# A change to a kernel

A Trainium2 kernel in raw Bass. Each change is traced through the code before it is run; then its result is given, and at the end why.

## The inputs

From the reference program:

~~~python
D_MODEL = 1024
BATCH = 1
SEQ = 1024
DEPTH = 1
LRU_WIDTH = 5 * D_MODEL // 4
LRU_BLOCKS = 16
LRU_BLOCK = LRU_WIDTH // LRU_BLOCKS
CONV_WIDTH = 4
LRU_C = 8.0
RW_HEAD = 64
RW_WIDTH = D_MODEL
RW_HEADS = RW_WIDTH // RW_HEAD
RW_DECAY_LORA = 64
RW_AAA_LORA = 64
RW_MV_LORA = 32
RW_GATE_LORA = 160
RW_LN_EPS = 64e-5
ATT_HEAD = 64
ATT_HEADS = D_MODEL // ATT_HEAD
ATT_KV_HEADS = ATT_HEADS // 4
ATT_GROUP = ATT_HEADS // ATT_KV_HEADS
ATT_WIDTH = ATT_HEADS * ATT_HEAD
KV_WIDTH = ATT_KV_HEADS * ATT_HEAD
WINDOW = 128
BLOCK = 128
D_FF = -(-8 * D_MODEL // (3 * 256)) * 256
N_BRANCH = 3
RMS_EPS = 1e-6
QK_EPS = 1e-6
NEG_INF = -1e30
RW_SIZES = (RW_WIDTH, RW_WIDTH, RW_WIDTH, RW_DECAY_LORA, RW_AAA_LORA, RW_GATE_LORA)
RW_COLS = sum(RW_SIZES)
RW_POINTS = tuple(int(v) for v in np.cumsum(RW_SIZES)[:-1])
IN_SIZES = (LRU_WIDTH, LRU_WIDTH, RW_COLS, ATT_WIDTH, KV_WIDTH, KV_WIDTH, N_BRANCH * D_MODEL)
IN_COLS = sum(IN_SIZES)
~~~

The reference program's inputs, by name, type and shape:

~~~text
x: float32 [1, 1024, 1024]
c: float32 [1, 1024]
w_ada: float32 [1, 1024, 6144]
b_ada: float32 [1, 6144]
w_in: float32 [1, 1024, 10528]
conv_w: float32 [1, 4, 1280]
conv_b: float32 [1, 1280]
lru_wa: float32 [1, 16, 80, 80]
lru_ba: float32 [1, 1280]
lru_wx: float32 [1, 16, 80, 80]
lru_bx: float32 [1, 1280]
lru_lambda: float32 [1, 1280]
w_lru_o: float32 [1, 1280, 1024]
rw_mu: float32 [1, 3360]
rw_w0: float32 [1, 1024]
rw_w2: float32 [1, 64, 1024]
rw_a0: float32 [1, 1024]
rw_a2: float32 [1, 64, 1024]
rw_g2: float32 [1, 160, 1024]
rw_kk: float32 [1, 1024]
rw_ka: float32 [1, 1024]
rw_rk: float32 [1, 1024]
rw_ln_w: float32 [1, 1024]
rw_ln_b: float32 [1, 1024]
rw_v0: float32 [0, 1024]
rw_v1: float32 [0, 1024, 32]
rw_v2: float32 [0, 32, 1024]
w_rw_o: float32 [1, 1024, 1024]
q_gain: float32 [1, 64]
k_gain: float32 [1, 64]
sinks: float32 [1, 16]
w_att_o: float32 [1, 1024, 1024]
w_out: float32 [1, 1024, 1024]
w_ffn_in: float32 [1, 1024, 5632]
w_ffn_out: float32 [1, 2816, 1024]
~~~

## The kernel

This version passes the check below. Parts that the changes do not touch are left out, as marked.

~~~python
import math
from contextlib import ExitStack
import numpy as np
import concourse.bass as bass
from concourse import mybir
F32 = mybir.dt.float32
F32R = mybir.dt.float32r
I32 = mybir.dt.int32
ALU = mybir.AluOpType
ACT = mybir.ActivationFunctionType
AX = mybir.AxisListType
P = 128
T = 1024
D = 1024
KT = D // P
# ... lines 16 to 23 left out
CHUNK = 64
CHUNKS = T // CHUNK
LEVELS = int(math.log2(CHUNK))
# ... lines 27 to 36 left out
PR_MU_WA, PR_MU_G0, PR_MU_G1, PR_ROWS = 80, 81, 82, 83
LP_CW, LP_CB, LP_BA, LP_BX, LP_LAM, LP_ROWS = 0, 40, 50, 60, 70, 80
LRU_ORDER = [("x", 0), ("x", 1), ("y", 0), ("x", 2), ("y", 1), ("x", 3), ("y", 2), ("x", 4), ("y", 3), ("y", 4)]
LRU_AT = {key: c for c, key in enumerate(LRU_ORDER)}
MOD_SH1, MOD_SC1, MOD_G1, MOD_SH2, MOD_SC2, MOD_G2, MOD_N = range(0, 56, 8)
C_ID, C_BD, C_ONE, C_ATT, C_AM, C_E2, C_RST, C_LV = 0, 128, 256, 384, 896, 1024, 1088, 2112
C_N = C_LV + 2 * LEVELS * CHUNK
# ... lines 44 to 54 left out
def constants():
    c = np.zeros((P, C_N), np.float32)
# ... lines 57 to 64 left out
    r, k = r % CHUNK, np.arange(CHUNK)[None, :]
    c[:, C_AM:C_AM + CHUNK] = k > r
    c[:, C_AM + CHUNK:C_AM + 2 * CHUNK] = k >= r
    c[:, C_E2:C_E2 + CHUNK] = k == r
    c[:, C_RST:C_RST + T] = np.arange(T)[None, :] % CHUNK != 0
    for lv in range(LEVELS):
        s = 2 ** lv
        at = C_LV + 2 * lv * CHUNK
        c[:, at:at + CHUNK] = (r // s % 2 == 1) & (k // s == r // s - 1)
        c[:, at + CHUNK:at + 2 * CHUNK] = (k // s % 2 == 1) & (r // s == k // s - 1)
# ... lines 75 to 91 left out
        self.before = i * PER[name] + at
        self.loads = i * (PER[name] // 2) + at // 2 - STREAM_START // 2
def build(nc, a, out):
    ctx = ExitStack()
    with ctx:
# ... lines 97 to 100 left out
        def dram(name, rows):
            return nc.dram_tensor(name, (rows, T), F32, kind="Internal").ap()
        y_a, y_b, y_c, gates = dram("y_a", LRU_W), dram("y_b", RW_W), dram("y_c", D), dram("gates_sig", 3 * D)
        x_hi = sb("x_hi", [P, KT, T], F32R)
        x_lo = sb("x_lo", [P, KT, T], F32R)
# ... lines 106 to 108 left out
        hid_hi = sb("hid_hi", [P, 2, T], F32R)
        hid_lo = sb("hid_lo", [P, 2, T], F32R)
        keep = sb("keep", [P, C_KEEP])
        rw_par = sb("rw_par", [P, P])
# ... lines 113 to 116 left out
        arena = sb("arena", [P, ARENA])
# ... lines 118 to 157 left out
        h_pe, h_tmp, h_hi, h_lo = made_by("pe", "xnT_done"), made_by("dve", "h_ready"), made_by("act", "h_high"), made_by("dve", "h_low")
# ... lines 159 to 162 left out
        def upto(n):
            return max(n, 0) + 1 if isinstance(n, int) else n + 1
# ... lines 165 to 167 left out
        def load_block(sp, blk, src, width):
            n = src.shape[1] * width
            dst = w_raw[:, blk.slot, 0:n].rearrange("p (k m) -> p k m", m=width)
            sp.wait_ge(s_wsplit, upto(blk.before - 1))
            wait_alone(sp)
            sp.dma_start(dst, src).then_inc(s_w[blk.slot], 16)
        def split_block(pool, blk, n):
# ... lines 175 to 180 left out
            nc.gpsimd.tensor_tensor(lo, raw, hi.bitcast(F32), ALU.subtract).then_inc(s_wsplit, 1)
        def three_passes(dst, w, x, first, last):
            (wh, wl), (xh, xl) = w, x
            n = len(dst)
            for m, (wp, xp) in enumerate(((wh, xh), (wh, xl), (wl, xh))):
                for h in range(n):
                    ins = nc.tensor.matmul(dst[h], wp, xp[h], start=first and m == 0, stop=last and m == 2)
            return ins
        def dense(pe, blk, width=P, tiles=KT, first=0, ready=None, after=None):
            pe.wait_ge(s_wsplit, upto(blk.before + 1))
            dst = [ps[0:width, 2 * blk.slot + h, :] for h in range(2)]
            for k in range(tiles):
# ... lines 193 to 195 left out
                w = [t[:, blk.slot, k * width:(k + 1) * width] for t in (w_hi, w_lo)]
                x = [[t[:, first + k, h * 512:(h + 1) * 512] for h in range(2)] for t in (x_hi, x_lo)]
                ins = three_passes(dst, w, x, k == 0, k == tiles - 1)
# ... lines 199 to 204 left out
        st0 = carve([("row_rw", P), ("row_lru", P), ("row_mod", P), ("xs", 8 * D), ("tmp", 2 * T), ("acc", 2 * 1024),
# ... lines 206 to 219 left out
        def load_parameters(act):
            for src, dst in (("rw_w0", PR_W0), ("rw_a0", PR_A0), ("rw_kk", PR_KK), ("rw_ka", PR_KA), ("rw_rk", PR_RK),
                             ("rw_ln_w", PR_LNW), ("rw_ln_b", PR_LNB)):
                act.dma_start(row_rw[dst:dst + 8, :], a[src][0].rearrange("(t p) -> t p", p=P)).then_inc(s_par, 16)
            mu = a["rw_mu"][0]
            act.dma_start(row_rw[PR_MU:PR_MU_G1, :], mu[0:26 * P].rearrange("(t p) -> t p", p=P)).then_inc(s_par, 16)
            act.dma_start(row_rw[PR_MU_G1:PR_ROWS, 0:32], mu[26 * P:26 * P + 32].rearrange("(t p) -> t p", t=1)).then_inc(s_par, 16)
            act.dma_start(row_lru[LP_CW:LP_CB, :], a["conv_w"][0].rearrange("j (t p) -> (j t) p", p=P)).then_inc(s_par, 16)
            for src, dst in (("conv_b", LP_CB), ("lru_ba", LP_BA), ("lru_bx", LP_BX), ("lru_lambda", LP_LAM)):
                act.dma_start(row_lru[dst:dst + LRU_T, :], a[src][0].rearrange("(t p) -> t p", p=P)).then_inc(s_par, 16)
            act.dma_start(sinks_b, a["sinks"].broadcast_to([P, 16])).then_inc(s_par, 16)
# ... lines 231 to 235 left out
        BATCH = CHUNKS // 2
        rw_at = {"t1": 5 * T + 8}
        rw = carve([("wa", T), ("g0", T), ("g1", T), ("xp", T + 8), ("A", T), ("t1", T), ("t2", T), ("sig", T), ("L", T),
                    ("ar", 2 * T), ("bn", T), ("kt", T), ("v", T), ("bv", T), ("g", T), ("gs", T),
                    ("lw", P), ("lg0", P), ("lg1", P), ("df", 2 * CHUNKS), ("ff", CHUNKS), ("kn", CHUNKS), ("ym", CHUNKS), ("yv", CHUNKS),
                    ("am", 4 * T), ("xx", 2 * T), ("y1", T)])
        al, rt = rw["ar"][:, 0:T], rw["ar"][:, T:2 * T]
        chunked = lambda ap: ap.rearrange("p (c n) -> p c n", c=CHUNKS)
        ar = rw["ar"].rearrange("p (s c n) -> p c s n", s=2, c=CHUNKS)
        scratch = arena[:, rw_at["t1"]:rw_at["t1"] + 4 * T]
        tk = scratch.rearrange("p (c q n) -> p c q n", c=CHUNKS, q=4)
        TK_V, TK_B, TK_K, TK_A = range(4)
        am = rw["am"].rearrange("p (c q n) -> p c q n", c=CHUNKS, q=4)
        AM_BA, AM_BR, AM_KA, AM_KR = range(4)
        xx = rw["xx"].rearrange("p (o c n) -> p o c n", o=2, c=CHUNKS)
        y1 = chunked(rw["y1"])
        gt, qq, ffm, SS = chunked(rt), chunked(rw["bn"]), chunked(rw["kt"]), chunked(al)
        HEADS = (slice(0, 64), slice(64, 128))
        def batch(B):
            return slice(B * BATCH, (B + 1) * BATCH)
        def blocks_of(ap, lv, odd):
            return ap.rearrange("p c (b two e) -> p c b two e", two=2, e=2 ** lv)[..., odd, :]
        def bank(B, n, rows=slice(0, P)):
            return ps[rows, 4 * B + (n + 2) % 4, :].rearrange("p (c n) -> p c n", n=CHUNK)
        masks = hid_hi[:, :, :].rearrange("p a n -> p (a n)")
        am_mask = masks[:, 0:2 * CHUNK].bitcast(F32)
        eye = masks[:, 2 * CHUNK:3 * CHUNK].bitcast(F32)
        reset = masks[:, 3 * CHUNK:3 * CHUNK + T].bitcast(F32)
        lv_mask = hid_lo[:, :, :].rearrange("p a n -> p (a n)")[:, 0:2 * LEVELS * CHUNK]
        s_mask, s_lw = sem("masks_loaded"), sem("lora_weights_loaded")
        mask_ready = made_by("dve", "masks_ready")
# ... lines 267 to 270 left out
        (a_xp, a_sa, a_sqk, a_gate, a_g, a_exp, a_f, a_wa) = made_by(
# ... lines 272 to 277 left out
        (v_mix, v_kn, v_c, v_fin, v_tk, v_am, v_x0, v_xu, v_w, v_qmg, v_s, v_post, v_zero) = made_by(
            "dve", "rw_stream_mixed", "rw_kk_scale_ready", "rw_prep", "rw_bonus_ready", "tokens_major_second_half", "pair_products_ready", "level0_ready",
            "level_ready", "solve_ready", "q_m_and_g_ready", "state_ready", "rw_post", "rw_zeroed")
        lr = carve([("xp", T + 8), ("xa", LRU_G * T), ("ga", T), ("gx", T), ("aa", T), ("a2", T), ("gy", T), ("ya", T),
                    ("gw", LRU_G * 4 * P), ("ada", 2 * 1024), ("acc", 1024), ("halo", 2 * T)])
        LRU_ARENA = 14 * T + 8 + 20 * P + 2048 + 1024
# ... lines 284 to 303 left out
        at_ = carve([("k", 2 * (T + P)), ("yc", 2 * T), ("mask", 512), ("s", 3 * T), ("pT", 2 * T), ("q1", 2 * T), ("sm", 96), ("rq", 64), ("rk", 16),
                     ("kss", 8), ("gk", 1), ("pad", 79), ("kvt", T), ("sq", 2 * T), ("q0", 2 * T), ("kv", 3 * 9 * P), ("kh", T)])
# ... lines 306 to 326 left out
        mg = carve([("x2", KT * T), ("mix", KT * T), ("gt", 2 * T), ("t", 2 * T), ("pad", 1536), ("yraw", 2 * T), ("more", T)])
        assert 20 * T + 1536 >= 12296 + 6 * T + 3 * 9 * P and LRU_ARENA <= ARENA
# ... lines 329 to 331 left out
        x_in = [mg["pad"][:, 0:T], mg["more"], yraw[:, 0, :], yraw[:, 1, :]]
# ... lines 333 to 339 left out
        m_lo, m_ev, m_xt, m_res, m_n, m_xn, m_nh, m_act, m_hl, m_dn = made_by(
            "dve", "operand_low", "merge_steps", "xT_ready", "residual_ready", "x2_norm_steps", "h2_scaled", "h2_ready", "hidden_ready", "hidden_low", "down_added")
        m_pe, m_ss, m_dd, m_op = made_by("pe", "xT_done", "x2_sums_done", "down_done", "out_transposed")
        BR = [("oa0", 4, "w_lru_o", 0, y_a, None), ("oa1", 3, "w_lru_o", 512, y_a, None), ("oa2", 3, "w_lru_o", 896, y_a, 0),
              ("oc0", 4, "w_att_o", 0, y_c, None), ("oc1", 4, "w_att_o", 512, y_c, 2),
              ("ob0", 4, "w_rw_o", 0, y_b, None), ("ob1", 4, "w_rw_o", 512, y_b, 1)]
        PARTS = (slice(0, 2), slice(2, 4))
        HALF = KT // 2
        NY = sum(kts for _, kts, *_ in BR)
        Y0 = [sum(kts for _, kts, *_ in BR[:g]) for g in range(len(BR))]
        M_EV = {"oa0": 1, "oa1": 1, "oa2": 2, "oc0": 1, "oc1": 3, "ob0": 1, "ob1": 3}
        Y_TICKS = tuple(ALL - UNITS + k for k in (1, 3, 5, 7))
        EV0, _n = {}, 0
        for nm, *_ in BR:
            EV0[nm] = _n
            _n += 8 * M_EV[nm]
        EV_ALL = _n
        def first_step(n):
            nm = BR[n // 8][0]
            return EV0[nm] + n % 8 * M_EV[nm] + 1
        lam_s = made_by("dve", "lambda_steps")
        bias_t = sb("bias_t", [P, 4])
        eps_qk, eps_rms, eps_ln, one_b = bias_t[:, 0:1], bias_t[:, 0:1], bias_t[:, 1:2], bias_t[:, 2:3]
        lsc = sb("lsc", [P, 32])
        SOFT = 5 + 16 + 5 + 3
# ... lines 365 to 371 stand in the diff
        N_PAR_DMA = 7 + 2 + 1 + 4 + 1
        nsinks = sb("nsinks", [P, 16])
        def by_sink(tile, gg, t):
            return tile[:, gg * 4 + 2 * t:gg * 4 + 2 * t + 2].unsqueeze(2).broadcast_to([P, 2, 2])
        def unit(U):
            return U // UNITS, U % UNITS // 4, U % 4 * 2
        def halves2(ap):
            return ap.rearrange("p o (h n) -> p (o h) n", h=2)
        def y1_count(i, lv, B):
            return i * N_Y1 + (lv - 1) * 2 + B + 1
        def xu_count(i, lv, B, o):
            return i * N_XU + ((lv - 1) * 4 + 2 * B + o if lv < LEVELS - 1 else (lv - 1) * 4 + B) + 1
        blockctx = ctx.enter_context(nc.Block())
        @blockctx.sync
        def _(sp):
            sp.dma_start(keep[:, :], a["consts"][:, 0:C_KEEP]).then_inc(s_const, 16)
            w_in, w_ada = a["w_in"][0], a["w_ada"][0]
            for c, (c0, w) in enumerate(((0, P), (P, P))):
                load_block(sp, Block("lora", c), cols(w_in, COL_LORA + c0, w), w)
            for t in range(8):
                sp.dma_start(xs[:, t, :], a["x"][0, t * P:(t + 1) * P, :]).then_inc(s_x[t // 4], 16)
            for part, (n0, n1) in enumerate(ADA_PARTS):
                for n in range(n0, n1):
                    if n >= ADA_SLOTS:
                        sp.wait_ge(ada_acc, upto(n - ADA_SLOTS + 1))
# ... lines 397 to 400 left out
            sp.wait_ge(h_lo, upto(KT))
            sp.dma_start(rw["am"][:, 0:C_N - C_AM], a["consts"][:, C_AM:C_N]).then_inc(s_mask, 16)
# ... lines 403 to 419 left out
            with sp.Fori(0, TURNS["lru"]) as g:
                for c, (kind, j) in enumerate(LRU_ORDER):
# ... lines 422 to 438 left out
            for gg in range(GROUPS):
                b = Block("att", 3 * gg)
                dst = w_raw[:, b.slot, :].rearrange("p (k s m) -> p k s m", k=KT, s=2)
                sp.wait_ge(s_wsplit, upto(b.before - 1))
                for s in range(2):
                    src = cols(w_in, COL_K + 256 * s + HEAD * gg, HEAD)
                    sp.dma_start(dst[:, :, s, :], src).then_inc(s_w[b.slot] if s else s_kfirst, 16)
# ... lines 446 to 460 left out
            for g, (nm, kts, wname, row0, _, gi) in enumerate(BR):
# ... lines 462 to 491 left out
                rows = wo[bass.ds(turn * (2 * P), 2 * P), part * 512:(part + 1) * 512].rearrange("(k p) m -> p k m", p=P)
                load_block(sp, blk, rows, 512)
            for part in range(2):
                load_up(Block("ffn_first", part), 0, part)
            with sp.Fori(0, TURNS["ffn"]) as i:
                for part in range(2):
                    load_up(Block("ffn", part, i), i * 2 + 1, part)
                for part in range(2):
                    load_up(Block("ffn", 2 + part, i), i * 2 + 2, part)
                for part in range(2):
                    load_down(Block("ffn", 4 + part, i), i, part)
            for part in range(2):
                load_up(Block("ffn_last", part), 2 * TURNS["ffn"] + 1, part)
            for part in range(2):
                load_down(Block("ffn_last", 2 + part), TURNS["ffn"], part)
            for t in range(8):
                sp.wait_ge(m_o, upto(t + 1))
                sp.dma_start(out[0, t * P:(t + 1) * P, :], mix[:, t, :]).then_inc(s_out, 16)
            sp.wait_ge(s_out, 8 * 16)
        @blockctx.gpsimd
        def _(pool):
            seed(pool, "pool")
            def split_turns(name, sizes):
                with pool.Fori(0, TURNS[name]) as i:
                    for c, n in enumerate(sizes):
# ... lines 517 to 527 stand in the diff
            split_turns("lru", [1024] * (2 * LRU_G))
            for c in range(PER["att"]):
                if c % 3 == 0:
                    pool.wait_ge(s_kfirst, (c // 3 + 1) * 16)
                split_block(pool, Block("att", c), 1024)
            for nm, kts, *_ in BR:
                split_turns(nm, [kts * P] * 2)
            for half in range(2):
                split_turns(f"wout{half}", [512] * 2)
            for c in range(2):
                split_block(pool, Block("ffn_first", c), 1024)
            split_turns("ffn", [1024] * 6)
            for c in range(4):
                split_block(pool, Block("ffn_last", c), 1024)
        @blockctx.tensor
        def _(pe):
            mm = nc.tensor.matmul
            seed(pe, "pe")
            pe.wait_ge(s_const, 16)
            pe.wait_ge(p0_dve, upto(1))
            pe.wait_ge(s_mod, 32)
            pe.transpose(ps[:, 6, 0:P], row_mod, ident).then_inc(p0_pe, 1)
            pe.wait_ge(p0_dve, upto(3))
            pe.wait_ge(s_par, N_PAR_DMA * 16)
            for k, row in enumerate((row_rw, row_lru)):
# ... lines 553 to 560 left out
            for part, (c0, c1) in enumerate(ADA_COLS):
# ... lines 562 to 570 left out
            for k in range(KT):
# ... lines 572 to 574 left out
                pe.wait_ge(h_lo, upto(k + 1))
# ... lines 576 to 581 left out
            pe.wait_ge(a_xp, upto(1))
            dense(pe, Block("lora", 2), width=32)
# ... lines 584 to 588 left out
            with pe.Fori(0, PAIRS) as i:
# ... lines 590 to 592 left out
                for h in range(2):
                    hs = slice(h * 512, (h + 1) * 512)
                    mm(ps[:, 4 + h, :], rw["lw"][0:64, :], rw["wa"][0:64, hs], start=True, stop=True)
                    ins = mm(ps[:, 6 + h, :], rw["lw"][64:128, :], rw["wa"][64:128, hs], start=True, stop=True)
# ... lines 597 to 599 left out
                pe.wait_ge(a_xp, upto(XP0 + i * 3 + 1))
                dense(pe, Block("rwkv", 2, i))
                def key_squares(k):
# ... lines 603 to 606 left out
                    if k < 4:
                        for c in range(CHUNKS // 4 * k, CHUNKS // 4 * (k + 1)):
                            for hp in HEADS:
                                ins = mm(ps[hp, 4, c:c + 1], rw["bv"][hp, c * CHUNK:(c + 1) * CHUNK], ones[hp, 0:1], start=True, stop=True)
                        if k == 3:
                            ins.then_inc(r_kks, 1)
                    if k in (4, 5):
                        h = k - 4
                        hs = slice(h * 512, (h + 1) * 512)
                        mm(ps[:, 6 + h, :], rw["lg0"], rw["g0"][:, hs], start=True, stop=False)
                        ins = mm(ps[:, 6 + h, :], rw["lg1"][0:32, :], rw["g1"][0:32, hs], start=False, stop=True)
                        if h == 1:
                            ins.then_inc(r_g, 1)
                pe.wait_ge(a_xp, upto(XP0 + i * 3 + 2))
                dense(pe, Block("rwkv", 3, i), after=key_squares)
                pe.wait_ge(a_xp, upto(XP0 + i * 3 + 3))
# ... lines 623 to 625 left out
                sums(4, headsum, rw["y1"]).then_inc(r_bon, 1)
                pe.wait_ge(v_c, upto(i * VC + VC))
                pe.wait_ge(v_mix, upto(XM0 + i * 6 + 6))
                pe.wait_ge(a_gate, upto(i * 3 + 2))
                each = [[(c, h, hp) for c in range(B * BATCH, (B + 1) * BATCH) for h, hp in enumerate(HEADS)] for B in range(2)]
                for B in range(2):
# ... lines 632 to 634 left out
                    for j in range(4 * B, 4 * B + 4):
                        tok = slice(j * P, (j + 1) * P)
                        for q, src in enumerate((rw["v"], rw["bn"], rw["kt"], al)):
                            ins = pe.transpose(ps[:, j, q * P:(q + 1) * P], src[:, tok], ident)
                    ins.then_inc(r_tk, 1)
                for B in range(2):
# ... lines 641 to 643 left out
                    for c in range(B * BATCH, (B + 1) * BATCH):
                        for src, at in ((rw["bn"], 0), (rw["kt"], 2 * CHUNK)):
                            for hp in HEADS:
                                dst = ps[hp, c // 2, c % 2 * 256 + at:c % 2 * 256 + at + 2 * CHUNK]
                                ins = mm(dst, src[hp, c * CHUNK:(c + 1) * CHUNK], ar[hp, c, :, :], start=True, stop=True)
                        if c % 4 == 3:
                            ins.then_inc(r_am, 1)
                for B in range(2):
                    pe.wait_ge(v_am, upto(i * 6 + 3 * B + 2))
                    wait_alone(pe)
                    for c, h, hp in each[B]:
                        ins = mm(bank(B, 1, hp)[:, c % BATCH, :], am[hp, c, AM_KA, :], tk[hp, c, TK_V, :], start=True, stop=True)
# ... lines 656 to 658 left out
                    for c, h, hp in each[B]:
                        ins = mm(bank(B, 0, hp)[:, c % BATCH, :], am[hp, c, AM_BA, :], ident[hp, hp], start=True, stop=True)
                    ins.then_inc(r_x0, 1)
                for lv in range(1, LEVELS):
                    for B in range(2):
                        if lv == 1:
                            pe.wait_ge(v_x0, upto(i * 4 + 2 * B + 2))
                        else:
                            pe.wait_ge(v_xu, upto(xu_count(i, lv - 1, B, 0)))
                        wait_alone(pe)
                        for c, h, hp in each[B]:
                            ins = mm(bank(B, 2, hp)[:, c % BATCH, :], am[hp, c, AM_BA, :], xx[hp, 0, c, :], start=True, stop=True)
                        ins.then_inc(r_y1, 1)
                    for B in range(2):
                        if lv == 1:
                            pe.wait_ge(a_ak, upto(i * 2 + B + 1))
                        else:
                            pe.wait_ge(v_xu, upto(xu_count(i, lv - 1, B, 1)))
                        pe.wait_ge(a_y1, upto(y1_count(i, lv, B)))
                        wait_alone(pe)
                        if lv < LEVELS - 1:
                            for c, h, hp in each[B]:
                                ins = mm(bank(B, 0, hp)[:, c % BATCH, :], xx[hp, 1, c, :], y1[hp, c, :], start=True, stop=True)
                            ins.then_inc(r_xu, 1)
                        for c, h, hp in each[B]:
                            ins = mm(bank(B, 1, hp)[:, c % BATCH, :], y1[hp, c, :], xx[hp, 1, c, :], start=True, stop=True)
                        ins.then_inc(r_xu, 1)
                for B in range(2):
                    pe.wait_ge(v_xu, upto(xu_count(i, LEVELS - 1, B, 1)))
                    wait_alone(pe)
                    for c, h, hp in each[B]:
                        ins = mm(bank(B, 3, hp)[:, c % BATCH, :], xx[hp, 1, c, :], tk[hp, c, TK_A, :], start=True, stop=True)
                    ins.then_inc(r_w, 1)
                    for c, h, hp in each[B]:
                        ins = mm(bank(B, 2, hp)[:, c % BATCH, :], xx[hp, 1, c, :], am[hp, c, AM_KA, :], start=True, stop=True)
                    ins.then_inc(r_w, 1)
                for B in range(2):
                    pe.wait_ge(v_w, upto(i * 4 + 2 * B + 1))
                    wait_alone(pe)
                    for c, h, hp in each[B]:
                        ins = mm(bank(B, 1, hp)[:, c % BATCH, :], tk[hp, c, TK_A, :], tk[hp, c, TK_B, :], start=True, stop=True)
# ... lines 700 to 702 left out
                    for c in range(B * BATCH, (B + 1) * BATCH):
                        for hp in HEADS:
                            mm(bank(B, 2, hp)[:, c % BATCH, :], tk[hp, c, TK_B, :], am[hp, c, AM_KA, :], start=True, stop=False)
                        for hp in HEADS:
                            ins = mm(bank(B, 2, hp)[:, c % BATCH, :], tk[hp, c, TK_K, :], tk[hp, c, TK_V, :], start=False, stop=True)
                    ins.then_inc(r_qmg, 1)
                    for c, h, hp in each[B]:
                        ins = mm(bank(B, 0, hp)[:, c % BATCH, :], tk[hp, c, TK_A, :], am[hp, c, AM_BR, :], start=True, stop=True)
                    ins.then_inc(r_qmg, 1)
                def y_own(c):
                    for hp in HEADS:
                        mm(bank(c // BATCH, 0, hp)[:, c % BATCH, :], am[hp, c, AM_BR, :], am[hp, c, AM_KA, :], start=True, stop=False)
                    for hp in HEADS:
                        ins = mm(bank(c // BATCH, 0, hp)[:, c % BATCH, :], am[hp, c, AM_KR, :], tk[hp, c, TK_V, :], start=False, stop=c == 0)
# ... lines 717 to 721 left out
                for c in range(1, CHUNKS):
# ... lines 723 to 726 left out
                    if c < CHUNKS - 1:
                        for hp in HEADS:
                            ins = mm(bank(c // BATCH, 3, hp)[:, c % BATCH, :], qq[hp, c, :], state[hp, :], start=True, stop=True)
                        ins.then_inc(r_s, 1)
                    for hp in HEADS:
                        ins = mm(bank(c // BATCH, 0, hp)[:, c % BATCH, :], gt[hp, c, :], state[hp, :], start=False, stop=True)
                    if c == CHUNKS - 1:
                        ins.then_inc(r_y, 1)
                    if c + 1 == BATCH:
# ... lines 736 to 741 left out
                for j in range(T // P):
# ... lines 743 to 759 left out
            with pe.Fori(0, TURNS["lru"]) as g:
                for c, (kind, j) in enumerate(LRU_ORDER):
# ... lines 762 to 817 left out
            def scores(U):
# ... lines 819 to 826 left out
                for nn in range(2):
                    n = n0 + nn
                    for h, hp in enumerate(HEADS):
# ... lines 830 to 842 left out
            def weigh_values(U):
# ... lines 844 to 846 left out
                for nn in range(2):
                    for kb in range(2):
                        for h, hp in enumerate(HEADS):
# ... lines 850 to 886 left out
            for g, (nm, kts, *_) in enumerate(BR):
# ... lines 888 to 908 left out
            for n, sq in enumerate((x2_acc, mt[:, 0, :], mt[:, 1, :])):
# ... lines 910 to 925 left out
            def down(name, c0, i, turn):
                pe.wait_ge(m_hl, upto(turn * 2 + 2))
                for m in range(8):
# ... lines 929 to 935 left out
                    dst = [ps[:, 4 + 2 * (m % 2) + h, :] for h in range(2)]
                    for k in range(FF_GROUP):
                        at = k * 512 + (m % 4) * P
                        w = [t[:, blk.slot, at:at + P] for t in (w_hi, w_lo)]
                        x = [[t[:, k, h * 512:(h + 1) * 512] for h in range(2)] for t in (hid_hi, hid_lo)]
                        ins = three_passes(dst, w, x, k == 0, k == FF_GROUP - 1)
# ... lines 942 to 967 left out
        def _(act):
            fn = nc.scalar.activation
            seed(act, "act")
            act.wait_ge(p0_dve, upto(1))
            load_modulation(act)
            act.wait_ge(p0_dve, upto(3))
            load_parameters(act)
            act.wait_ge(p0_dve, upto(4))
            fn(mod[:, 48:56], mod[:, 48:56], ACT.Silu).then_inc(p0_act, 1)
            for t in range(8):
                if t % 4 == 0:
                    act.wait_ge(s_x[t // 4], 16 * 4)
                if t >= 2:
                    act.wait_ge(p0_act, upto(t))
                fn(sq0[:, t % 2, :], xs[:, t, :], ACT.Square, accum_out=sumsq[:, t:t + 1]).then_inc(p0_act, 1)
            act.wait_ge(p0_act, upto(9))
            act.wait_ge(p0_dve, upto(5))
            fn(rstd, sumsq, ACT.Sqrt, scale=1.0 / D, bias=eps_rms).then_inc(p0_act, 1)
            act.wait_ge(p0_dve, upto(9))
            for t in range(8):
                fn(xs[:, t, :], xs[:, t, :], ACT.Copy, scale=rstd[:, t:t + 1]).then_inc(p0_act, 1)
            act.wait_ge(lam_s, upto(2))
            fn(rate2, rate, ACT.Exp, scale=-1.0).then_inc(p0_act, 1)
            for k in range(KT):
                act.wait_ge(h_tmp, upto(k + 1))
                fn(x_hi[:, k, :], h_tmpb[:, k % 2, :], ACT.Copy).then_inc(h_hi, 1)
            xp = rw["xp"]
            def copy_stream(blk, count, mixed, width=P):
# ... lines 996 to 1002 stand in the diff
                if c == 0:
                    fn(rw["wa"][0:64, :], rw["wa"][0:64, :], ACT.Tanh).then_inc(a_wa, 1)
                else:
                    t = rw["g0"] if c == 1 else rw["g1"][0:32, :]
                    fn(t, t, ACT.Sigmoid).then_inc(a_wa, 1)
            with act.Fori(0, PAIRS) as i:
                par = lambda c: rw_par[:, bass.ds(i + c, 1)]
                def stream(s):
                    copy_stream(Block("rwkv", s, i), None, XM0 + i * 6 + 2 * s)
                def gate(c):
                    blk = Block("rwkv", 3 + c, i)
                    act.wait_ge(s_dense, upto(blk.before + 1))
                    act.wait_ge(s_gst, upto(i * 48 + c * 16))
                    fn(halves(rw["gs"]), pair_of(blk.slot), ACT.Sigmoid).then_inc(a_gate, 1)
                    act.wait_ge(a_gate, upto(i * 3 + c + 1))
                    act.dma_start(gates[bass.ds(c * D + i * P, P), :], rw["gs"]).then_inc(s_gst, 16)
                stream(0)
                act.wait_ge(r_lwa, upto(i + 1))
                fn(halves(rw["sig"]), ps[:, 4:6, :], ACT.Sigmoid, bias=par(PR_W0)).then_inc(a_sa, 1)
                fn(halves(rw["A"]), ps[:, 6:8, :], ACT.Sigmoid, bias=par(PR_A0)).then_inc(a_sa, 1)
                act.wait_ge(v_c, upto(i * VC + PREP.index("ff") + 1))
                fn(rw["ff"], rw["df"][:, 0:CHUNKS], ACT.Exp, scale=-DECAY).then_inc(a_f, 1)
                act.wait_ge(v_c, upto(i * VC + PREP.index("before") + 1))
                fn(rw["sig"], rw["sig"], ACT.Exp, scale=-DECAY).then_inc(a_exp, 1)
                act.wait_ge(s_yb, upto(i * 16))
# ... lines 1028 to 1038 left out
                for B in range(2):
                    act.wait_ge(r_tk, upto(i * 2 + B + 1))
                    for h, hp in enumerate(HEADS):
                        src = ps[0:64, 4 * B:4 * B + 4, :].rearrange("p j (q h n) -> p j q h n", q=4, h=2)[:, :, :, h, :]
                        fn(tk[hp, B * BATCH:(B + 1) * BATCH:2, :, :], src, ACT.Copy).then_inc(a_tk, 1)
                for B in range(2):
                    act.wait_ge(r_ak, upto(i * 2 + B + 1))
                    fn(am[:, batch(B), AM_KA, :], bank(B, 1), ACT.Copy).then_inc(a_ak, 1)
                for lv in range(1, LEVELS):
                    for B in range(2):
                        act.wait_ge(r_y1, upto(y1_count(i, lv, B)))
                        fn(blocks_of(y1[:, batch(B), :], lv, 0), blocks_of(bank(B, 2), lv, 0), ACT.Copy).then_inc(a_y1, 1)
# ... lines 1051 to 1056 left out
                for h, hp in enumerate(HEADS):
# ... lines 1058 to 1062 left out
            with act.Fori(0, TURNS["lru"]) as g:
# ... lines 1064 to 1066 left out
                for c, (kind, j) in enumerate(LRU_ORDER):
                    blk = Block("lru", c, g)
                    lp = lambda row: lru_par[:, bass.ds(g * LRU_G + (row + j), 1)]
                    if kind == "x":
# ... lines 1071 to 1073 left out
                        fn(halves(lr["xp"][:, 3:T + 3]), pair_of(blk.slot), ACT.Copy).then_inc(l_ev, 1)
# ... lines 1075 to 1238 left out
        def _(dve):
# ... lines 1240 to 1251 left out
            step(v.tensor_scalar(mod[:, MOD_SC1:MOD_SC1 + 8], mod[:, MOD_SC1:MOD_SC1 + 8], 1.0, None, ALU.add))
            for k, dst in enumerate((rw_par, lru_par)):
                dve.wait_ge(p0_pe, upto(k + 2))
                step(v.tensor_copy(dst[:, :], ps[:, 4 + k, 0:P]))
# ... lines 1256 to 1261 left out
            for part, (n0, n1) in enumerate(ADA_PARTS):
                for n in range(n0, n1):
# ... lines 1264 to 1268 left out
                    else:
                        dve.wait_ge(ada_acc, upto(n - 1))
                        ins = v.scalar_tensor_tensor(acc, ada_w0[:, n % ADA_SLOTS, :], c_k, acc, ALU.mult, ALU.add)
                    ins.then_inc(ada_acc, 1)
                if part == 0:
                    dve.wait_ge(p0_act, upto(10))
                    step(v.reciprocal(rstd, rstd))
            def ada_add(part):
                c0, c1 = ADA_COLS[part]
                dve.wait_ge(ada_pe, upto(part + 1))
                v.tensor_tensor(mod[:, c0:c1], ps[:, part, c0:c1], mod[:, c0:c1], ALU.add).then_inc(ada_out, 1)
            ada_add(0)
            ada_add(1)
            dve.wait_ge(ada_out, upto(2))
            def modulate(k):
                dve.wait_ge(h_pe, upto(k + 1))
                if k >= 2:
                    dve.wait_ge(h_lo, upto(k - 1))
                v.tensor_scalar(halves(h_tmpb[:, k % 2, :]), pair_of(2 + k % 2), mod[:, MOD_SC1 + k:MOD_SC1 + k + 1], mod[:, MOD_SH1 + k:MOD_SH1 + k + 1],
                                ALU.mult, ALU.add).then_inc(h_tmp, 1)
            modulate(0)
            ada_add(2)
            for k in range(KT):
                if k + 1 < KT:
                    if k == 1:
                        dve.wait_ge(ada_out, upto(3))
# ... lines 1295 to 1300 stand in the diff
            dve.wait_ge(p0_act, upto(19))
            step(v.tensor_scalar(z, e, 2.0, None, ALU.add))
            step(v.reciprocal(z, z))
            step(v.tensor_tensor(z, z, e, ALU.mult))
            step(v.tensor_tensor(z2, z, z, ALU.mult))
            step(v.tensor_scalar(acc, z2, 2.0 / 19, 2.0 / 17, ALU.mult, ALU.add))
            for m in (15, 13, 11, 9, 7, 5, 3, 1):
                step(v.tensor_tensor(acc, acc, z2, ALU.mult))
                step(v.tensor_scalar(acc, acc, 2.0 / m, None, ALU.add))
            step(v.tensor_tensor(acc, acc, z, ALU.mult))
            step(v.tensor_scalar(z, lam, -1.0, 0.0, ALU.mult, ALU.max))
            step(v.tensor_tensor(acc, acc, z, ALU.add))
            step(v.tensor_scalar(rate, acc, -8.0, None, ALU.mult))
            step(v.tensor_scalar(rate2, acc, -16.0, None, ALU.mult))
# ... lines 1315 to 1340 stand in the diff
                def prep(name, ins, wait=True):
                    assert PREP[count[0]] == name
                    count[0] += 1
                    ins.then_inc(v_c, 1)
                    if wait:
                        dve.wait_ge(v_c, upto(i * VC + count[0]))
                def mixed(s, dst):
                    mix_stream(XP0 + i * 3 + s + 1, XM0 + i * 6 + 2 * s, dst, par(PR_MU + 8 * s))
                t1, t2, A, L, sig, bn, kt = (rw[n] for n in ("t1", "t2", "A", "L", "sig", "bn", "kt"))
                mixed(0, rt)
                dve.wait_ge(a_sa, upto(i * 2 + 1))
                prep("L", v.tensor_tensor_scan(L, reset, sig, 0.0, ALU.mult, ALU.add))
                Lc, df, mid = chunked(L), rw["df"][:, 0:CHUNKS], rw["df"][:, CHUNKS:2 * CHUNKS]
                m = CHUNK // 2 - 1
                prep("mid", v.tensor_copy(mid.unsqueeze(2), Lc[:, :, m:m + 1]))
                prep("df", v.tensor_tensor(df.unsqueeze(2), Lc[:, :, CHUNK - 1:CHUNK], mid.unsqueeze(2), ALU.subtract))
                prep("ff", v.tensor_tensor(df[:, 0:CHUNKS - 1], df[:, 0:CHUNKS - 1], mid[:, 1:CHUNKS], ALU.add))
                prep("Lc", v.tensor_tensor(Lc, Lc, mid.unsqueeze(2).broadcast_to([P, CHUNKS, CHUNK]), ALU.subtract))
                prep("before", v.tensor_tensor(sig, L, sig, ALU.subtract))
                mixed(1, kt)
                prep("kk", v.tensor_scalar(t1, kt, par(PR_KK), None, ALU.mult))
                dve.wait_ge(a_sa, upto(i * 2 + 2))
                prep("gain", v.tensor_scalar(bn, A, -1.0, par(PR_KA), ALU.add, ALU.mult))
                prep("k", v.scalar_tensor_tensor(kt, bn, 1.0, kt, ALU.add, ALU.mult))
                prep("b", v.scalar_tensor_tensor(bn, t1, -1.0, A, ALU.mult, ALU.mult))
                prep("rk", v.scalar_tensor_tensor(rw["y1"], rt, par(PR_RK), kt, ALU.mult, ALU.mult))
# ... lines 1367 to 1380 left out
                kn_b = kn.unsqueeze(2).broadcast_to([P, CHUNKS, CHUNK])
                mixed(2, rw["v"])
# ... lines 1383 to 1385 left out
                for B in range(2):
                    dve.wait_ge(r_tk, upto(i * 2 + B + 1))
                    for h, hp in enumerate(HEADS):
                        src = ps[64:128, 4 * B:4 * B + 4, :].rearrange("p j (q h n) -> p j q h n", q=4, h=2)[:, :, :, h, :]
                        v.tensor_copy(tk[hp, B * BATCH + 1:(B + 1) * BATCH:2, :, :], src).then_inc(v_tk, 1)
                for k in range(4):
                    dve.wait_ge(r_am, upto(i * 4 + k + 1))
                    v.tensor_tensor(rw["am"][:, k * T:(k + 1) * T].rearrange("p (c n) -> p c n", n=2 * CHUNK),
                                    ps[:, 2 * k:2 * k + 2, :].rearrange("p b (c n) -> p (b c) n", n=2 * CHUNK),
                                    am_mask.unsqueeze(1).broadcast_to([P, 8, 2 * CHUNK]), ALU.mult).then_inc(v_am, 1)
                    if k % 2 == 1:
                        B = k // 2
                        part = am[:, batch(B), AM_BA, :]
# ... lines 1399 to 1401 left out
                for B in range(2):
                    dve.wait_ge(v_am, upto(i * 6 + 3 * B + 3))
                    wait_alone(dve)
                    v.copy_predicated(blocks_of(xx[:, 1, batch(B), :], 0, 1), level_mask(0, 1), blocks_of(am[:, batch(B), AM_BA, :], 0, 1)).then_inc(v_x0, 1)
                    dve.wait_ge(r_x0, upto(i * 2 + B + 1))
                    wait_alone(dve)
                    v.copy_predicated(blocks_of(xx[:, 0, batch(B), :], 0, 0), level_mask(0, 0), blocks_of(bank(B, 0), 0, 0)).then_inc(v_x0, 1)
                for lv in range(1, LEVELS):
                    for B in range(2):
                        for o in range(2):
                            if lv == LEVELS - 1 and o == 0:
                                continue
                            dve.wait_ge(r_xu, upto(xu_count(i, lv, B, o)))
                            wait_alone(dve)
                            v.copy_predicated(blocks_of(xx[:, o, batch(B), :], lv, o), level_mask(lv, o), blocks_of(bank(B, o), lv, o)).then_inc(v_xu, 1)
                for B in range(2):
                    for n, dst in enumerate((tk[:, batch(B), TK_A, :], am[:, batch(B), AM_KA, :])):
                        dve.wait_ge(r_w, upto(i * 4 + 2 * B + n + 1))
                        v.tensor_tensor(dst, bank(B, 3 - n), kn_b[:, batch(B), :], ALU.mult).then_inc(v_w, 1)
                for B in range(2):
                    dve.wait_ge(r_qmg, upto(i * 6 + 3 * B + 1))
                    v.tensor_tensor(qq[:, batch(B), :], bank(B, 1), eye.unsqueeze(1).broadcast_to([P, BATCH, CHUNK]), ALU.add).then_inc(v_qmg, 1)
                    dve.wait_ge(r_qmg, upto(i * 6 + 3 * B + 2))
                    v.tensor_tensor(ffm[:, batch(B), :], bank(B, 2), rw["ff"][:, batch(B)].unsqueeze(2).broadcast_to([P, BATCH, CHUNK]), ALU.mult).then_inc(v_qmg, 1)
                    dve.wait_ge(r_qmg, upto(i * 6 + 3 * B + 3))
                    v.tensor_tensor(gt[:, batch(B), :], bank(B, 0), gt[:, batch(B), :], ALU.add).then_inc(v_qmg, 1)
                for B in range(2):
                    dve.wait_ge(v_qmg, upto(i * 6 + 3 * B + 2))
                    for c in range(max(1, B * BATCH), min((B + 1) * BATCH, CHUNKS - 1)):
                        dve.wait_ge(r_s, upto(i * STEPS + c))
                        v.scalar_tensor_tensor(SS[:, c + 1, :], bank(B, 3)[:, c % BATCH, :], rw["ff"][:, c:c + 1], ffm[:, c, :], ALU.mult, ALU.add).then_inc(v_s, 1)
# ... lines 1433 to 1438 left out
                y_ps = ps[:, 2:7:4, :].rearrange("p b (c n) -> p b c n", n=CHUNK)
                by_batch = lambda ap: ap.rearrange("p (b c n) -> p b c n", b=2, n=CHUNK)
                wide = lambda ap: ap.rearrange("p (b c) -> p b c", b=2).unsqueeze(3).broadcast_to([P, 2, BATCH, CHUNK])
                dve.wait_ge(r_y, upto(i + 1))
                after(v.tensor_reduce(ym.rearrange("p (b c) -> p b c", b=2), y_ps, AX.X, ALU.add))
                after(v.scalar_tensor_tensor(by_batch(A), wide(ym), -1.0 / RW_H, y_ps, ALU.mult, ALU.add))
                dve.wait_ge(a_ysq, upto(i + 1))
                after(v.tensor_reduce(yv, chunked(t1), AX.X, ALU.add))
                dve.wait_ge(a_yr, upto(i + 1))
                after(v.reciprocal(yv, yv))
                after(v.tensor_tensor(chunked(A), chunked(A), yv.unsqueeze(2).broadcast_to([P, CHUNKS, CHUNK]), ALU.mult))
                dve.wait_ge(r_yt, upto(i + 1))
                for h, hp in enumerate(HEADS):
# ... lines 1452 to 1454 left out
                after(v.tensor_scalar(t2, t2, par(PR_LNW), par(PR_LNB), ALU.mult, ALU.add))
                after(v.tensor_tensor(t2, t2, rw["bv"], ALU.add))
                after(v.tensor_tensor(t2, t2, rw["g"], ALU.mult))
            v.memset(lr["xp"][:, 0:3], 0.0).then_inc(l_z, 1)
            v.memset(lr["gw"], 0.0).then_inc(gw_zero, 1)
            xpv, gx, a2, aa, ya, gy = (lr[k] for k in ("xp", "gx", "a2", "aa", "ya", "gy"))
            def conv(g, j):
# ... lines 1462 to 1465 left out
                v.tensor_scalar(xa, xpv[:, 3:3 + T], lp(LP_CW + 3 * LRU_T), lp(LP_CB), ALU.mult, ALU.add).then_inc(l_cv, 1)
                for q in range(3):
                    dve.wait_ge(l_cv, upto(g * (4 * LRU_G) + (4 * j + q + 1)))
                    v.scalar_tensor_tensor(xa, xpv[:, q:q + T], lp(LP_CW + q * LRU_T), xa, ALU.mult, ALU.add).then_inc(l_cv, 1)
            def later_ada(g, j):
                for q in range(ADA_PHASE):
# ... lines 1472 to 1477 left out
                    else:
                        dve.wait_ge(ada_acc, upto(g * ADA_G + (ADA_ACC0 + n)))
                        ins = v.scalar_tensor_tensor(ada_acc1, ada_w1[:, n % 2, :], c_k, ada_acc1, ALU.mult, ALU.add)
                    ins.then_inc(ada_acc, 1)
            def later_ada_add(g, u):
                dve.wait_ge(l_ada, upto(g * ADA_U + (u + 1)))
                cols8 = mod[:, bass.ds(g * (8 * ADA_U) + (16 + 8 * u), 8)]
                v.tensor_tensor(cols8, ps[:, 4, 0:8], cols8, ALU.add).then_inc(ada_out, 1)
# ... lines 1486 to 1494 left out
            def recur(g, j):
                dve.wait_ge(l_u, upto(g * (3 * LRU_G) + (3 * j + 2)))
                dve.wait_ge(l_exp, upto(g * (2 * LRU_G) + (2 * j + 2)))
                v.tensor_tensor_scan(gx, aa, gx, 0.0, ALU.mult, ALU.add).then_inc(l_u, 1)
# ... lines 1499 to 1528 left out
            def k_sums(gg):
# ... lines 1530 to 1535 left out
                v.tensor_reduce(at_["kss"], kk3, AX.X, ALU.add).then_inc(t_n, 1)
            def k_norm(gg):
# ... lines 1538 to 1540 left out
                v.tensor_tensor(kh4, akv[:, gg % 3, 1:9, 0:HEAD].unsqueeze(2).broadcast_to([P, 8, 2, HEAD]),
                                rk[:, gg % 2, :].unsqueeze(2).unsqueeze(3).broadcast_to([P, 8, 2, HEAD]), ALU.mult).then_inc(t_n, 1)
# ... lines 1543 to 1547 left out
            def peaks(U):
# ... lines 1549 to 1553 left out
                if n0 == 0:
                    mask = amask.unsqueeze(1).broadcast_to([P, 2, 2, 256])
                else:
                    mask = amask[:, 1:2, :].unsqueeze(1).broadcast_to([P, 2, 2, 256])
                v.tensor_tensor(sc, ps[:, BANK_S:BANK_S + 2, :].rearrange("p h (n k) -> p h n k", n=2), mask, ALU.add).then_inc(t_d, 1)
# ... lines 1559 to 1566 left out
                v.tensor_tensor(sm[:, SM_SINK, :, :], by_sink(sinks_b, gg, t), neg, ALU.add).then_inc(t_d, 1)
            def divide(U):
                sm, sc = asm[:, U % 4, :, :, :], asc[:, U % 3, :, :, :]
                dve.wait_ge(t_e, upto(U * 5 + 5))
                v.tensor_tensor(sm[:, SM_DEN, :, :], sm[:, SM_SUM, :, :], sm[:, SM_SINK, :, :], ALU.add).then_inc(t_dc, 1)
# ... lines 1572 to 1574 left out
                v.tensor_tensor(sc, sc, sm[:, SM_INV, :, :].unsqueeze(3).broadcast_to([P, 2, 2, 256]), ALU.mult).then_inc(t_p, 1)
            def low_y(g, k):
                at = HALF * (g % 2) + k
                dve.wait_ge(m_hi, upto(Y0[g] + k + 1))
                v.tensor_tensor(x_lo[:, at, :], yraw[:, (Y0[g] + k) % 2, :], x_hi[:, at, :].bitcast(F32), ALU.subtract).then_inc(m_lo, 1)
# ... lines 1580 to 1597 left out
            v.tensor_scalar(mod[:, MOD_SC2:MOD_SC2 + 8], mod[:, MOD_SC2:MOD_SC2 + 8], 1.0, None, ALU.add).then_inc(ada_fix, 1)
# ... lines 1599 to 1606 left out
            for g, (nm, kts, _, _, _, gi) in enumerate(BR):
                for part in PARTS:
                    with dve.Fori(part.start, part.stop) as i:
                        for c in range(2):
# ... lines 1611 to 1617 left out
                            elif gi is None:
                                v.tensor_tensor(partial, pair_of(blk.slot), partial, ALU.add).then_inc(m_ev, 1)
                            else:
                                v.tensor_tensor(halves(t), pair_of(blk.slot), partial, ALU.add).then_inc(m_ev, 1)
# ... lines 1622 to 1625 left out
                                else:
                                    v.tensor_tensor(t, t, gtl[:, c, :], ALU.mult).then_inc(m_ev, 1)
                                    dve.wait_ge(m_ev, upto(m0 + 2))
                                    v.tensor_tensor(acc, acc, t, ALU.add).then_inc(m_ev, 1)
                    split_y(g + 1, part)
                gated += gi is not None
            for m in range(KT):
                at = (HALF * (len(BR) % 2) + m) % KT
                dve.wait_ge(m_hi, upto(NY + m + 1))
                v.tensor_tensor(x_lo[:, at, :], mix[:, m, :], x_hi[:, at, :].bitcast(F32), ALU.subtract).then_inc(m_lo, 1)
            dve.wait_ge(m_xt, upto(8))
            def residual(half, i, c):
# ... lines 1638 to 1640 left out
                v.scalar_tensor_tensor(r, pair_of(blk.slot), mod[:, bass.ds(i * 2 + (MOD_G1 + c), 1)], r, ALU.mult, ALU.add).then_inc(m_res, 1)
# ... lines 1642 to 1645 left out
            for m in range(KT):
                residual(1, m // 2, m % 2)
                if 2 <= m < 7:
                    dve.wait_ge(m_sq, upto(m))
                    dve.wait_ge(m_n, upto(m - 2))
                    v.tensor_tensor(x2_acc, x2_acc, mt[:, (m - 1) % 2, :], ALU.add).then_inc(m_n, 1)
            dve.wait_ge(m_ss, upto(1))
            v.tensor_reduce(sumsq, ps[:, 4, 0:24].rearrange("p (s b) -> p b s", s=3), AX.X, ALU.add).then_inc(m_n, 1)
# ... lines 1654 to 1662 left out
            for k in range(KT):
# ... lines 1664 to 1668 left out
                v.scalar_tensor_tensor(x_lo[:, k, :], mt[:, k % 2, :], mod[:, MOD_SH2 + k:MOD_SH2 + k + 1], x_hi[:, k, :].bitcast(F32), ALU.add, ALU.subtract).then_inc(m_nh, 1)
# ... lines 1670 to 1673 left out
            def hidden_low(tile, t):
                dve.wait_ge(m_act, upto(tile + 1))
                dve.wait_ge(m_hh, upto(tile + 1))
                v.tensor_tensor(hid_lo[:, t, :], mt[:, t, :], hid_hi[:, t, :].bitcast(F32), ALU.subtract).then_inc(m_hl, 1)
            def add_down(name, c0, i, turn):
                for m in range(8):
# ... lines 1680 to 1686 left out
                    v.scalar_tensor_tensor(r, ps[:, 4 + 2 * (m % 2):6 + 2 * (m % 2), :], mod[:, MOD_G2 + m:MOD_G2 + m + 1], r, ALU.mult, ALU.add).then_inc(m_dn, 1)
# ... lines 1688 to 1701 left out
def kernel(**inputs):
# ... lines 1703 to 1711 left out
    aps["consts"] = nc.dram_tensor("in_consts", (P, C_N), F32, kind="ExternalInput").ap()
    out = nc.dram_tensor("out", (1, T, D), F32, kind="ExternalOutput").ap()
    build(nc, aps, out)
    return _run(nc, [arrays], core_ids=[0]).results[0]["out"]
~~~

## The check

Each version is built for the chip and then run in the instruction-level simulator with its race detector on. The run must end, and the outputs must be finite and agree with the reference within bounds. A version can fail by a data race, a semaphore race, a deadlock, NaN or inf, wrong values, a read of memory that it has not written, or a refusal by the build. The simulator fills memory that was never written with NaN and refuses most reads of bytes that still belong to an earlier tile.

## Change 1, to the kernel above

~~~diff
--- before.py
+++ after.py
@@ -365,7 +365,6 @@
         PREP = ("L", "mid", "df", "ff", "Lc", "before", "kk", "gain", "k", "b", "rk", "al", "rt", "bt", "kt")
         VC = len(PREP)
         POST = 10
-        VZ = 2
         STEPS = CHUNKS - 2
         N_Y1, N_XU = 2 * (LEVELS - 1), 4 * (LEVELS - 2) + 2
         XP0, XM0 = 3, 6
@@ -517,11 +516,11 @@
                         split_block(pool, Block(name, c, i), n)
             for c, n in enumerate((1024, 1024, 256)):
                 split_block(pool, Block("lora", c), n)
-            pool.wait_ge(mask_ready, upto(2))
             with pool.Fori(0, PAIRS) as i:
                 for c in range(6):
                     split_block(pool, Block("rwkv", c, i), 1024)
                     if c == 1:
+                        pool.wait_ge(mask_ready, upto(2))
                         pool.wait_ge(r_w, upto(i * 4))
                         wait_alone(pool)
                         nc.gpsimd.tensor_copy(rw["xx"].rearrange("p (c n) -> p c n", n=CHUNK), eye.unsqueeze(1).broadcast_to([P, 2 * CHUNKS, CHUNK])).then_inc(x_id, 1)
@@ -996,7 +995,7 @@
                 act.wait_ge(s_dense, upto(blk.before + 1))
                 act.wait_ge(v_mix, upto(mixed))
                 fn(halves(xp[0:width, 1:T + 1]), ps[0:width, 2 * blk.slot:2 * blk.slot + 2, :], ACT.Copy).then_inc(a_xp, 1)
-            act.wait_ge(v_zero, upto(VZ))
+            act.wait_ge(h_lo, upto(KT))
             for c, width in enumerate((P, P, 32)):
                 copy_stream(Block("lora", c), c, 2 * c, width)
                 act.wait_ge(v_mix, upto(2 * c + 2))
@@ -1295,6 +1294,27 @@
                     modulate(k + 1)
                 dve.wait_ge(h_hi, upto(k + 1))
                 v.tensor_tensor(x_lo[:, k, :], h_tmpb[:, k % 2, :], x_hi[:, k, :].bitcast(F32), ALU.subtract).then_inc(h_lo, 1)
+            dve.wait_ge(h_lo, upto(KT))
+            v.memset(rw["xp"][:, 0:1], 0.0).then_inc(v_zero, 1)
+            def level_mask(lv, o):
+                m = lv_mask[:, (2 * lv + o) * CHUNK:(2 * lv + o + 1) * CHUNK].bitcast(I32).unsqueeze(1).broadcast_to([P, BATCH, CHUNK])
+                return blocks_of(m, lv, o)
+            xp = rw["xp"]
+            def mix_stream(copied, mixed, dst, mu, width=P):
+                dve.wait_ge(a_xp, upto(copied))
+                x0, x1 = xp[0:width, 0:T], xp[0:width, 1:T + 1]
+                v.tensor_tensor(dst, x0, x1, ALU.subtract).then_inc(v_mix, 1)
+                dve.wait_ge(v_mix, upto(mixed + 1))
+                v.scalar_tensor_tensor(dst, dst, mu, x1, ALU.mult, ALU.add).then_inc(v_mix, 1)
+                dve.wait_ge(v_mix, upto(mixed + 2))
+            for c, (dst, width) in enumerate(((rw["wa"], P), (rw["g0"], P), (rw["g1"][0:32, :], 32))):
+                mix_stream(c + 1, 2 * c, dst, rw_par[0:width, PR_MU_WA + c:PR_MU_WA + c + 1], width)
+                if c == 1:
+                    dve.wait_ge(s_mask, 16)
+                    v.tensor_copy(hid_lo[:, :, :].rearrange("p a n -> p (a n)")[:, 0:2 * LEVELS * CHUNK], rw["am"][:, C_LV - C_AM:C_N - C_AM]).then_inc(mask_ready, 1)
+                    v.tensor_copy(masks[:, 0:C_LV - C_AM], rw["am"][:, 0:C_LV - C_AM]).then_inc(mask_ready, 1)
+                    v.memset(rw["y1"], 0.0).then_inc(v_zero, 1)
+                    dve.wait_ge(mask_ready, upto(2))
             e, z = rate2, small[:, 66:66 + LRU_T]
             z2 = lsc[:, 0:LRU_T]
             acc = lsc[:, 16:16 + LRU_T]
@@ -1315,26 +1335,6 @@
             for k, val in enumerate((64e-5, 1.0)):
                 step(v.memset(bias_t[:, k + 1:k + 2], val))
             assert steps[0] == 9 + SOFT - 1, steps[0]
-            dve.wait_ge(h_lo, upto(KT))
-            v.memset(rw["xp"][:, 0:1], 0.0).then_inc(v_zero, 1)
-            dve.wait_ge(s_mask, 16)
-            v.tensor_copy(hid_lo[:, :, :].rearrange("p a n -> p (a n)")[:, 0:2 * LEVELS * CHUNK], rw["am"][:, C_LV - C_AM:C_N - C_AM]).then_inc(mask_ready, 1)
-            v.tensor_copy(masks[:, 0:C_LV - C_AM], rw["am"][:, 0:C_LV - C_AM]).then_inc(mask_ready, 1)
-            v.memset(rw["y1"], 0.0).then_inc(v_zero, 1)
-            dve.wait_ge(mask_ready, upto(2))
-            def level_mask(lv, o):
-                m = lv_mask[:, (2 * lv + o) * CHUNK:(2 * lv + o + 1) * CHUNK].bitcast(I32).unsqueeze(1).broadcast_to([P, BATCH, CHUNK])
-                return blocks_of(m, lv, o)
-            xp = rw["xp"]
-            def mix_stream(copied, mixed, dst, mu, width=P):
-                dve.wait_ge(a_xp, upto(copied))
-                x0, x1 = xp[0:width, 0:T], xp[0:width, 1:T + 1]
-                v.tensor_tensor(dst, x0, x1, ALU.subtract).then_inc(v_mix, 1)
-                dve.wait_ge(v_mix, upto(mixed + 1))
-                v.scalar_tensor_tensor(dst, dst, mu, x1, ALU.mult, ALU.add).then_inc(v_mix, 1)
-                dve.wait_ge(v_mix, upto(mixed + 2))
-            for c, (dst, width) in enumerate(((rw["wa"], P), (rw["g0"], P), (rw["g1"][0:32, :], 32))):
-                mix_stream(c + 1, 2 * c, dst, rw_par[0:width, PR_MU_WA + c:PR_MU_WA + c + 1], width)
             with dve.Fori(0, PAIRS) as i:
                 par = lambda c: rw_par[:, bass.ds(i + c, 1)]
                 count = [0]
~~~

### Trace

1. The hunks, in diff order.
 - Hunk 1 removes the constant `VZ = 2`.
 - Hunk 2 (pool) moves `pool.wait_ge(mask_ready, upto(2))` from before the PAIRS loop to inside it at `c == 1`, just before the copy of `eye` into `rw["xx"]`.
 - Hunk 3 (act) replaces `act.wait_ge(v_zero, upto(VZ))` with `act.wait_ge(h_lo, upto(KT))`, before the three lora copies into `xp[0:width, 1:T + 1]`.
 - Hunk 4 (dve) adds, before the lambda steps: the `h_lo` wait, the memset of `rw["xp"][:, 0:1]`, `level_mask`, `mix_stream` and the three lora mixes. The mask copies and the `rw["y1"]` memset now sit after the mix of `c == 1`.
 - Hunk 5 removes the same work from behind the lambda steps.

2. Hunk 1. Does a printed line still use `VZ`? Its one printed use was `act.wait_ge(v_zero, upto(VZ))`, and hunk 3 removes it. No printed line waits on `v_zero` any more. The two memsets still increment it.

3. Hunk 2, values. `upto(2)` is 3: a seed of 1 plus two increments, one from each mask copy. `mask_ready` is never raised again in the printed lines, so a wait for 3 is met at i = 0, at a middle pair and at the last one. At i = 0 pool splits blocks 0 and 1 of `rwkv`, waits for 3, then reads `eye`. `eye` is `masks[:, 2 * CHUNK:3 * CHUNK]`, inside the columns written by `v.tensor_copy(masks[:, 0:C_LV - C_AM], ...)`. The write comes before the read by that wait. The splits that now run earlier touch the weight buffers, not the masks. The body of `split_block` is partly left out; its own waits were not edited.

4. Could hunk 2 and hunk 4 form a cycle? DVE reaches `dve.wait_ge(s_mask, 16)` after mixing lora 0 and 1.
 - That DMA is issued by SP after `sp.wait_ge(h_lo, upto(KT))`, which DVE has already satisfied.
 - The mixes need `a_xp` at 2 and then 3. ACT needs `s_dense` for lora 0 and 1, and PE needs the pool splits of `lora`, which stand before the pool wait.
 - For lora 2, PE waits for `a_xp` at `upto(1)` = 2, which ACT gives after lora 0.
 - Pool at `c == 1` waits on DVE, and DVE at that point waits on nothing that pool still owes.
 No cycle shows.

5. Hunk 4, the xp buffer on later trips. For c = 1 ACT waits for `v_mix` at `upto(2)` = 3, meaning both instructions of mix 0 have finished, then overwrites `xp[:, 1:T+1]`. For c = 2 it waits for 5. In the pair loop, stream 0 at i = 0 uses `XM0` = 6, a wait for 7, after all three lora mixes. The write after read on columns 1 to T is guarded.

6. Hunk 4, the masks. The source is `rw["am"][:, 0:C_N - C_AM]`. C_N is 2112 + 2·6·64 = 2880, so the DMA fills 1984 columns. The copies read 1216 to 1983 and 0 to 1215, both inside. The `s_mask` wait precedes both, and `dve.wait_ge(mask_ready, upto(2))` follows both. `reset` ends at column 192 + 1024 = 1216, also inside. This closes.

7. Hunk 4, `rw["y1"]`. The memset is in DVE's queue after mix 1. Its next printed writer is the `rk` preparation in the pair loop, also on DVE. Between them stand mix 2, whose two instructions are waited on through `v_mix`, the lambda steps and many waited `prep` instructions. The Trainium skill's VectorE page says one intervening DVE operation or a semaphore removes the stale same-engine read it measured, and many stand here. ACT writes y1 only after `r_y1`, far down the chain. No fault is certain here.

8. Lambda steps. They keep their relative order, so the `steps[0] == 9 + SOFT - 1` count is unchanged: none of the moved instructions goes through `step`. `p0_act` reaches the value for 19 from `fn(rate2, rate, ACT.Exp, ...)`, which ACT issues before its h copies, so DVE waiting for it later is harmless. The `eps_ln` memset stands before the pair loop, and ACT uses the pair results only after waits on `v_c`. The allocation of `small` is left out, so aliasing with the arena cannot be tested.

9. Hunk 3 and column 0 of xp. The writer is `v.memset(rw["xp"][:, 0:1], 0.0).then_inc(v_zero, 1)`. The first reader is mix 0: `x0, x1 = xp[0:width, 0:T], xp[0:width, 1:T + 1]` and then `v.tensor_tensor(dst, x0, x1, ALU.subtract)`. `x0` includes column 0. Who orders the two?
 - In the earlier version ACT waited for `v_zero` at 3, both memsets complete, before its first `a_xp` increment, and DVE waited for `a_xp` before the subtract. The chain was memset, `v_zero`, ACT copy, `a_xp`, subtract. DVE also had two mask copies, the y1 memset and a `mask_ready` wait in between.
 - Now ACT waits for `h_lo` at `upto(8)` = 9. Those increments come from the `x_lo` subtractions, issued before the memset. ACT then waits for `s_dense` for lora 0 and for `v_mix` at `upto(0)` = 1, the seed. None of these depends on the memset.

10. Does another path carry the order to the subtract? `s_dense` for lora 0 comes from PE, whose inputs are the split weights and x_hi, x_lo. PE waits for `h_lo`, not `v_zero`. `a_xp` at 2 therefore says the ACT copy is done and nothing about the memset. The DVE stream between memset and subtract holds two Python definitions, which emit nothing, and `dve.wait_ge(a_xp, upto(copied))`. No DVE instruction and no wait on `v_zero` stands between.

11. Does DVE's own queue close it? The Trainium skill's VectorE page warns that the pipeline flush between two operations does not make a same-engine read after write safe, and that a semaphore or an intervening operation is needed. The held-instruction rule does not help either: both start in quadrant 0 of SBUF, so a differing start quadrant does not hold the subtract. The kernel treats DVE this way elsewhere, as in `dve.wait_ge(v_mix, upto(mixed + 1))` between the subtract and the multiply-add on `dst`. The wait on `a_xp` will usually take long in time, but it creates no ordering with the memset.

12. Weighing. The masks, the pool wait, the xp reuse and the progress of all engines close on printed waits. The memset of xp column 0 against the first subtract on DVE has no ordering path once the `v_zero` wait is gone, and this is independent of schedule for a detector that follows semaphores. In elapsed time the zero would probably land, so wrong values are the less likely symptom. The forecast is that the race detector reports the unordered write and read of `xp[:, 0:1]`.

Verdict before the run: it fails with a data race (chance of passing: 14 in 100).

### Result

The version failed with a data race.

~~~text
RaceCondition: Single-core race (core 0)
READ(arena) without proper synchronization with prior op WRITE(arena) which is DVE instruction #47, but this READ is only synchronized with DVE instructions through #46.
Prior Instruction I-10853 : DVE Memset wait:S[h_low]>=9 out=[dt.float32@arena_set+3072:[[25472, 128], [1, 1]]] mode=Const constant=0  update:S[rw_zeroed]++1
Current Instruction I-10855 : DVE TensorTensor wait:S[rw_stream_copied]>=2 out=[dt.float32@arena_set:[[25472, 128], [1, 1024]]] in=[dt.float32@arena_set+3072:[[25472, 128], [1, 1024]], dt.float32@arena_set+3073:[[25472, 128], [1, 1024]]] op=AluOpType.subtract  update:S[rw_stream_mixed]++1
~~~

## Trying a fix

Steps 9 to 11 found this fault: DVE instruction #47 writes arena column 3072, `rw["xp"][:, 0:1]`, and the subtract reads it behind `a_xp` at 2 only. DVE must wait for `v_zero` at `upto(1)`, without delaying ACT's copies.

~~~diff
--- before.py
+++ after.py
@@ -1297,4 +1297,5 @@
             dve.wait_ge(h_lo, upto(KT))
             v.memset(rw["xp"][:, 0:1], 0.0).then_inc(v_zero, 1)
+            dve.wait_ge(v_zero, upto(1))
             def level_mask(lv, o):
                 m = lv_mask[:, (2 * lv + o) * CHUNK:(2 * lv + o + 1) * CHUNK].bitcast(I32).unsqueeze(1).broadcast_to([P, BATCH, CHUNK])
~~~

The wait for 2 counts the seed and the `xp` memset, so column 0 is written before any mix reads it. The `rw["y1"]` memset increments later in the same queue, after this wait, so the count stays sound and nothing blocks. That memset lost its own waiter, but later `v_mix` waits stand before the `rk` write. The left-out allocation of `small` and left-out waits are the remaining risk of a hidden fault. Chance of passing: 86 in 100.

The patched version passed the check.

The pass confirms the cause and that the mixes run behind one added wait; the patched version was not run on a chip. The patch cures the fault and gives up only DVE's freedom to pass the memset early. "DVE must wait" is too strong: ACT waiting for `v_zero` at `upto(1)` before its first copy would also carry the order, but it would hold ACT's copies behind the memset. The `rw["y1"]` memset needed no wait of its own for this check.

## Why change 1 failed

A read of what the same engine wrote needs a semaphore path from the write's own completion or from later compute work on that engine, or an explicit drain between the two. The checker's message shows this pair unordered, and the Trainium skill's VectorE page says that the pipeline flush does not make a same-engine read after a write safe. Before the change, `act.wait_ge(v_zero, upto(VZ))` supplied such a path. `dve.wait_ge(mask_ready, upto(2))` supplied a second one, since the mask copies it counts came after the memset on DVE. The change removed the first and moved the second behind the mix of `c == 1`.

Whether a chip would be harmed is unclear: the page measured consecutive operations, while here a PE and ACT chain normally passes in between, though nothing requires the memset to be done.

The trace in hindsight. Steps 9 and 10 decided it, and both hold: `a_xp` at 2 "says the ACT copy is done and nothing about the memset". The first result bears out step 11, since DVE queue order gives no ordering in the checker. Step 7 found no certain fault in the `rw["y1"]` memset, and the patched version passed without a wait for it; the waits on `v_mix` after mix 2 stand between it and the `rk` write. Step 12's "would probably land" was a guess about timing, step 8 left the aliasing of `small` open, and step 3 rested partly on left-out lines.

To carry over. When a wait on another engine is replaced by one on an earlier event, or the waited work between a DVE write and a DVE read is moved away, check that some semaphore raised by that write itself, or by later compute work on that engine, still reaches the read, or that an explicit drain stands between the two.
